# Hybrid transformer layer: gated and differential attention, cross attention, product-key experts

A Trainium2 kernel in raw Bass, and a series of changes to it. Each change is traced through the code, then its result is given.

Weights stream from HBM as a sequence of 1568 units: the sync queue loads pairs into four `raw` slots, ScalarE's `hi` copies each unit into one of four `w_hi` slots, VectorE's `lo` subtracts to form `w_lo`, and TensorE multiplies both parts into PSUM. The counts `raw_in`, `hi_done`, `lo_done` and `used` order this chain, and ScalarE and VectorE run `LEAD` = 3 units ahead of TensorE. Attention heads, norms, transposes and expert selection are slotted between units at fixed steps `r`, handed from engine to engine by semaphores of their own. The expert part runs in two halves of 64 keys: gates for both are built in the first half, and those of the second are saved by GpSimd DMAs from `gate_st` to `later_gates` and loaded back into `arena` at `W`. Activations and gates are then multiplied into coefficients for the output products.

## The inputs

The reference program's inputs, by name, type and shape:

~~~text
x: float32 [1, 256, 2048]
mem: float32 [1, 256, 2048]
norm_mix_g: float32 [1, 2048]
w_in: float32 [1, 2048, 5120]
sgu_norm_g: float32 [1, 8, 128]
sgu_w: float32 [1, 8, 128, 128]
sgu_b: float32 [1, 8, 128]
q_norm_g: float32 [1, 64]
k_norm_g: float32 [1, 64]
lambda_q1: float32 [1, 64]
lambda_k1: float32 [1, 64]
lambda_q2: float32 [1, 64]
lambda_k2: float32 [1, 64]
diff_subln_g: float32 [1, 128]
rel_bias: float32 [32, 8]
w_out: float32 [1, 2048, 2048]
norm_cross_g: float32 [1, 2048]
norm_mem_g: float32 [1, 2048]
w_cq: float32 [1, 2048, 2048]
w_ckv: float32 [1, 2048, 4096]
cq_norm_g: float32 [1, 512]
ck_norm_g: float32 [1, 512]
w_co: float32 [1, 2048, 2048]
norm_ffn_g: float32 [1, 2048]
peer_wq: float32 [1, 2048, 2048]
peer_keys: float32 [1, 8, 2, 128, 128]
peer_u: float32 [1, 16384, 2048]
peer_v: float32 [1, 16384, 2048]
~~~

## The kernel

This version passes the check below. Parts that the changes do not touch are left out, as marked.

~~~python
from contextlib import ExitStack
import concourse.bass as bass
from concourse import mybir
ALU = mybir.AluOpType
ACT = mybir.ActivationFunctionType
AX = mybir.AxisListType
F32 = mybir.dt.float32
F32R = mybir.dt.float32r
U32 = mybir.dt.uint32
ds = bass.ds
P = 128
D = 2048
KC = D // P
TT = 2
TOK = TT * P
EPS = 1e-6
NB = 512
SUB = 512
SLOTS = 4
SMALLS = 14
FREE = 650
LEAD = 3
SGU_H, SGU_D = 8, 128
DIFF_H, DIFF_D, DIFF_V = 8, 64, 128
CROSS_H = 4
CROSS_D = D // CROSS_H
CH = CROSS_D // P
PH, NK, TOPK = 8, 128, 16
HALF = NK // 2
LAM_INIT = 0.2
NEG = -1.0e30
LOW = -3.0e38
BLK = KC
N_IN, N_CKV, N_OUT, N_CQ, N_CO, N_PQ = 10, 8, 4, 4, 4, 4
U_IN = 0
U_CKV = U_IN + N_IN * BLK
U_OUT = U_CKV + N_CKV * BLK
U_CQ = U_OUT + N_OUT * BLK
U_CO = U_CQ + N_CQ * BLK
U_PQ = U_CO + N_CO * BLK
U_U = [U_PQ + N_PQ * BLK, 0]
U_V = [U_U[0] + HALF * 4, 0]
U_U[1] = U_V[0] + HALF * 4
U_V[1] = U_U[1] + HALF * 4
U_END = U_V[1] + HALF * 4
ITS = HALF // 2
TPI = 16
PLAIN = ITS - TOK // TPI - 1
HOT = 4
MT = 0
Z = 8192
ZW = 5120
ZU, ZV, ZQ, ZK, ZVD = 0, 1024, 2048, 3072, 4096
MEM = 18432
SG, WS = 22528, 23552
KV = 18432
H = 26624
BI = 30720
KT = 8192
CQ = 12288
QT = 16384
XN = 8192
KEYS = 30720
PQ = 18432
PQT = 22528
CAND, EQ = 22528, 24576
PK = 26624
G = 0
W = 16384
R = G + HALF // 2 * TOK
SPITCH = 384
def at_least(eng, sem, value):
    if not isinstance(value, int) or value > 0:
        eng.wait_ge(sem, value)
class Steps:
    def __init__(self, eng, sem):
        self.eng, self.sem, self.n = eng, sem, 0
    def done(self, ins):
        ins.then_inc(self.sem, 1)
        self.n = self.n + 1
        return self.n
    def upto(self, n):
        self.eng.wait_ge(self.sem, n)
    def settle(self):
        self.eng.wait_ge(self.sem, self.n)
    def run(self, ins):
        self.done(ins)
        self.settle()
def hybrid_layer(nc, x, mem, w_in, w_ckv, w_out, w_cq, w_co, peer_wq, peer_u, peer_v, peer_keys, mix_g, mem_g,
                 cross_g, ffn_g, sgu_g, sgu_w, sgu_b, q_g, k_g, lambdas, subln_g, rel_bias, bucket_of, cq_g, ck_g, out):
    ctx = ExitStack()
    with ctx:
        def sb(name, shape, dt=F32):
            return ctx.enter_context(nc.sbuf_tensor(name, shape, dt))
        def sem(name):
            return ctx.enter_context(nc.semaphore(name))
        with nc.sbuf_tensor("m_hi", [P, KC, TOK], F32R) as m_hi, nc.sbuf_tensor("m_lo", [P, KC, TOK], F32R) as m_lo:
            pass
        arena = sb("arena", [P, 32768])
        with ExitStack() as late:
            def lsb(name, shape, dt=F32):
                return late.enter_context(nc.sbuf_tensor(name, shape, dt))
# ... lines 103 to 105 left out
            with nc.sbuf_tensor("gate_st", [P, 2, 8, HALF], F32) as gate_st:
# ... lines 107 to 152 left out
        def mix_chunks(a, i):
            return a[:].rearrange("p (s h) t -> p s h t", s=2)[:, :, ds(i, 1), :].rearrange("p s o t -> p s (o t)")
        def pk(col, m):
            return arena[:, PK + col + P * m:PK + col + P * (m + 1)]
        def pk_gate(m):
            return pk(3328, m)
# ... lines 159 to 174 left out
        ps = [ctx.enter_context(nc.psum_tensor(f"ps{i}", [P, 512], F32)) for i in range(8)]
# ... lines 176 to 181 left out
        TURNS = ("x", "mem", "mix", "h1", "ck", "cq", "oc", "h2", "h2n", "pq")
# ... lines 183 to 197 left out
        qk_scaled, qk_turned, qk_ready = sem("qk_scaled"), sem("qk_turned"), sem("qk_ready")
        score_ps, logit_ready, prob_ready = sem("score_ps"), sem("logit_ready"), sem("prob_ready")
        a_ready, aT_ps, aT_ready = sem("a_ready"), sem("aT_ps"), sem("aT_ready")
        o_ps, o_rms, o_ready = sem("o_ps"), sem("o_rms"), sem("o_ready")
        sgu_out, u_staged = sem("sgu_out"), sem("u_staged")
        kc_ready, x_rms = sem("kc_ready"), sem("x_rms")
        x_score, x_max, x_prob, x_rsum = sem("x_score"), sem("x_max"), sem("x_prob"), sem("x_rsum")
        x_pT, x_pT_out, x_o, x_o_out = sem("x_pT"), sem("x_pT_out"), sem("x_o"), sem("x_o_out")
        xn_ready = sem("xn_ready")
        keys_in, h_saved = sem("keys_in"), sem("h_saved")
        sc_ps, sc_out = sem("sc_ps"), sem("sc_out")
        gate_in, gate_exp, picks_ready = sem("gate_in"), sem("gate_exp"), sem("picks_ready")
        gelu_done = sem("gelu_done")
        hot_ready, gate_ps, gate_out = sem("hot_ready"), sem("gate_ps"), sem("gate_out")
        gates_saved = [sem(f"gates_saved{b}") for b in range(2)]
        gates_back = sem("gates_back")
        coef, coef_hi, coef_ready = sem("coef"), sem("coef_hi"), sem("coef_ready")
        acc_out, res_in, stored = sem("acc_out"), sem("res_in"), sem("stored")
        scratch = nc.dram_tensor("toeplitz_rows", [DIFF_H, SPITCH], F32, kind="Internal").ap()
        shifted = nc.dram_tensor("toeplitz_copies", [DIFF_H, P, SPITCH], F32, kind="Internal").ap()
        later_gates = nc.dram_tensor("later_gates", [P, TOK * HALF], F32, kind="Internal").ap()
        x_t = x.rearrange("(t p) d -> p t d", p=P)
        mem_t = mem.rearrange("(t p) d -> p t d", p=P)
        out_t = out.rearrange("(t p) d -> p t d", p=P)
        block = ctx.enter_context(nc.Block())
        @block.sync
        def _(sp):
            def tile(u, src, row):
                s = (u // 2) % SLOTS
                if u >= 2 * SLOTS:
                    sp.wait_ge(lo_done, u - 2 * SLOTS + 2)
                sp.dma_start(raw[:, s], src[row].rearrange("p (a n) -> p a n", a=2)).then_inc(raw_in[s], 16)
            def tiles(u0, src, row0, count):
                with sp.Fori(0, count // SLOTS) as i:
                    for s in range(SLOTS):
                        sp.wait_ge(lo_done, i * (2 * SLOTS) + (u0 + 2 * s - 2 * SLOTS + 2))
                        sp.dma_start(raw[:, s], src[ds(i * SLOTS + (row0 + s), 1)]
                                     .rearrange("o p (a n) -> p (o a) n", a=2)).then_inc(raw_in[s], 16)
# ... lines 236 to 266 left out
        def _(pool):
# ... lines 268 to 285 left out
            pool.wait_ge(bias_in, 16)
            pool.affine_select(out=bias, in_=bias, compare_op=ALU.is_ge, fill=NEG, base=P,
                               pattern=[[0, DIFF_H], [-1, TOK]], channel_multiplier=1).then_inc(masked, 1)
            pool.wait_ge(sgu_out, 1)
            with pool.Fori(0, DIFF_H) as i:
                pool.wait_ge(qk_turned, i + 1)
                pool.tensor_copy(u_st, z[:, :, ds(i * P + ZU, P)]).then_inc(u_staged, 1)
            pool.wait_ge(added, N_OUT + N_CO)
            pool.dma_start(out_t, xh).then_inc(h_saved, 16)
            pool.wait_ge(h_saved, 16)
            with pool.Fori(0, TOK // TPI) as i:
                for b in range(2):
                    pool.wait_ge(gate_out, i * 4 + (2 * b + 2))
                    pool.dma_start(later_gates[:, ds(i * (TPI * HALF) + 8 * b * HALF, 8 * HALF)],
                                   gate_st[:, b].rearrange("p a b -> p (a b)")).then_inc(gates_saved[b], 16)
            for half in range(2):
                if half:
                    pool.wait_ge(coef, HALF)
                    for b in range(2):
                        pool.wait_ge(gates_saved[b], 16 * TOK // TPI)
                    with pool.Fori(0, TOK // TPI) as i:
                        pool.wait_ge(used, i * 8 + U_U[1])
                        pool.dma_start(arena[:, ds(i * (TPI * HALF) + W, TPI * HALF)],
                                       later_gates[:, ds(i * (TPI * HALF), TPI * HALF)]).then_inc(gates_back, 16)
                pool.wait_ge(coef_ready, half * HALF + HALF // 2 + 16)
                pool.dma_start(res, out_t).then_inc(res_in, 16)
                for n in range(8):
                    s, m = n // 2, n % 2
                    pool.wait_ge(acc_out, half * 8 + n + 1)
                    pool.dma_start(out_t[:, m, s * NB:(s + 1) * NB], res[:, m, s * NB:(s + 1) * NB]).then_inc(stored, 16)
                pool.wait_ge(stored, 128 * (half + 1))
        @block.scalar
        def _(act):
            st_ = Steps(act, act_step)
            def hi(u):
                act.wait_ge(raw_in[u % 8 // 2], 16 * (u // 8 + 1))
                at_least(act, used, u - 3)
                act.activation(w_hi[:, u % 4], raw[:, u % 8 // 2, u % 2], ACT.Copy).then_inc(hi_done, 1)
            def hi_loop(i, per, u0, r):
                s = (r % 8) // 2
                act.wait_ge(raw_in[s], i * (2 * per) + 16 * ((u0 + r) // 8 + 1))
                act.wait_ge(used, i * per + (u0 + r - 3))
                act.activation(w_hi[:, r % 4], raw[:, s, r % 2], ACT.Copy).then_inc(hi_done, 1)
            def copy_block(u_end, parity, dst, scale, func=ACT.Copy):
                act.wait_ge(used, u_end)
                for m in range(TT):
                    ins = act.activation(dst(m), ps[2 * parity + m][:], func, scale=scale(m))
                ins.then_inc(evac, 1)
            def turn_part(t, j, bank, gain, dst=a_hi):
                act.wait_ge(turned[t], j + 1)
                if gain is None:
                    ins = act.activation(dst[:, 2 * j:2 * j + 2, :], ps[bank][:].rearrange("p (a b) -> p a b", a=2), ACT.Copy)
                else:
                    for kk in range(2):
                        k = 2 * j + kk
                        ins = act.activation(dst[:, k, :], ps[bank][:, kk * TOK:(kk + 1) * TOK], ACT.Copy,
                                             scale=gains[:, gain, k:k + 1])
                ins.then_inc(turn_hi[t], 1)
            def turn_whole(t, j, bank, dst, gain):
                act.wait_ge(turned[t], j + 1)
                for kk in range(2):
                    ins = act.activation(dst(kk), ps[bank][:, kk * TOK:(kk + 1) * TOK], ACT.Copy, scale=gain(kk))
                ins.then_inc(turn_out[t], 1)
            def square(n, m, src, junk_):
                st_.run(act.activation(junk_, src[:, m], ACT.Square, accum_out=ss[:, 2 * n + m:2 * n + m + 1]))
            def root(n):
                act.activation(rs[:, 2 * n:2 * n + 2], ss[:, 2 * n:2 * n + 2], ACT.Sqrt, bias=eps[:, 0:1],
                               scale=1.0 / D).then_inc(sums, 1)
            act.wait_ge(gain_in, 16)
            act.wait_ge(consts, 4)
            for j in range(3):
                turn_part("x", j, 4 + j % 4, 0)
                hi(j)
            for b in range(N_IN):
                for r in range(BLK):
                    hi(U_IN + b * BLK + r + LEAD)
                    if b == 0 and r % 2 == 0 and 2 <= r <= 10:
                        turn_part("x", r // 2 + 2, 4 + (r // 2 + 2) % 4, 0)
                    if b == 0 and r in (11, 13):
                        if r == 11:
                            for s in range(SLOTS):
                                act.wait_ge(x_in[s], 16)
                        square(0, (r - 11) // 2, xh, z[:, 0, 0:D])
                    if b == 0 and r == 14:
                        root(0)
                    if b == 1 and r == 2:
                        act.wait_ge(small_in, 16 * SMALLS)
# ... lines 373 to 388 left out
                                       bias=eps[:, 0:1], scale=1.0 / DIFF_D).then_inc(grp_root, 1)
                    if b == 6 and r == 2:
                        act.wait_ge(lam_sum, 2)
                        act.activation(lam[:, 2:4], lam[:, 0:2], ACT.Exp).then_inc(lam_exp, 1)
                if b == 0:
                    act.wait_ge(rstds, 1)
                copy_block(U_IN + (b + 1) * BLK, b % 2, lambda m: z[:, m, b * NB:(b + 1) * NB], lambda m: rs[:, m:m + 1],
                           ACT.Gelu if b < 4 else ACT.Copy)
            act_n0 = st_.n
            def head(i, odd):
                h = i * 2 + odd
                st_.n = i * 4 + (2 * odd + act_n0)
                for r in range(BLK):
                    hi_loop(i, 2 * BLK, U_CKV, odd * BLK + r + LEAD)
                    if r == 1:
                        act.wait_ge(qk_turned, h + 1)
                        for c in range(2):
                            rows = slice(64 * c, 64 * c + 64)
                            act.activation(qz[rows, c], ps[4][rows, 0:TOK], ACT.Copy, scale=qkg[rows, 0:1])
                        act.activation(kz, ps[4][:, TOK:2 * TOK], ACT.Copy, scale=qkg[:, 1:2]).then_inc(qk_ready, 1)
                    if r == 2:
                        act.activation(sm[:, 2, 15:16], eps[:], ACT.Exp)
                    if r == 4:
                        for qt in range(TT):
                            kn = P * (qt + 1)
                            act.wait_ge(logit_ready, i * 4 + (2 * odd + qt + 1))
                            for c in range(2):
                                ins = act.activation(logit[:, qt, c, 0:kn], logit[:, qt, c, 0:kn], ACT.Exp,
                                                     bias=sm[:, 0, 2 * qt + c:2 * qt + c + 1],
                                                     accum_out=sm[:, 1, 2 * qt + c:2 * qt + c + 1])
                            ins.then_inc(prob_ready, 1)
                    if r == 9:
                        act.wait_ge(aT_ps, h + 1)
                        act.activation(aT, ps[4][:, 0:3 * P].rearrange("p (a b) -> p a b", a=3), ACT.Copy).then_inc(aT_ready, 1)
                    if r == 11:
                        act.wait_ge(o_ps, h + 1)
                        for m in range(TT):
# ... lines 426 to 433 left out
                copy_block(i * (2 * BLK) + (U_CKV + (odd + 1) * BLK), odd, lambda m: kv[:, m, ds(h * NB, NB)],
                           lambda m: rs[:, 2 + m:3 + m])
            with act.Fori(0, DIFF_H // 2) as i:
                for odd in range(2):
                    head(i, odd)
# ... lines 439 to 463 left out
            for b in range(N_OUT):
                for r in range(BLK):
                    hi(U_OUT + b * BLK + r + LEAD)
                    if b and r in (3, 5):
                        turn_part("h1", 2 * (b - 1) + r // 4, 6 + r // 4, 2, m_hi)
# ... lines 469 to 476 left out
            for b in range(N_CQ):
                for r in range(BLK):
                    hi(U_CQ + b * BLK + r + LEAD)
                    if b == 0:
                        if r in (3, 5):
# ... lines 482 to 492 left out
            for b in range(N_CO):
                for r in range(BLK):
                    hi(U_CO + b * BLK + r + LEAD)
                    if b == 0:
                        cross(CROSS_H - 1, r)
# ... lines 498 to 508 left out
            for b in range(N_PQ):
                for r in range(BLK):
                    hi(U_PQ + b * BLK + r + LEAD)
                    if b == 0:
                        if r in (3, 5):
# ... lines 514 to 519 left out
                    else:
                        peer_queries(b - 1, r)
                    if b == 1 and r % 2:
                        turn_part("h2n", r // 2, 6 + r // 2 % 2, 3)
                if b == 0:
                    act.wait_ge(rstds, 4)
                copy_block(U_PQ + (b + 1) * BLK, b % 2, lambda m: pq[:, m, b * NB:(b + 1) * NB], lambda m: rs[:, 6 + m:7 + m])
            def activations(i, half, it0, tokens, after=None):
                def gelu(jl):
                    act.wait_ge(used, i * 8 + (U_U[half] + 8 * it0 + 4 * (jl + 1)))
                    act.activation(arena[:, ds(i * (2 * TOK) + (G + (2 * it0 + jl) * TOK), TOK)], ps[jl][:, 0:TOK],
                                   ACT.Gelu).then_inc(gelu_done, 1)
                def gates(g):
                    act.wait_ge(gate_ps, i * TPI + (HOT + HOT * (g + 1)))
                    at_least(act, gates_saved[g // 2], i * 16)
                    src = ps[2 + g][:].rearrange("p (t j) -> p t j", j=NK)
                    act.activation(arena[:, ds(i * (TPI * HALF) + (W + HOT * g * HALF), HOT * HALF)]
                                   .rearrange("p (t j) -> p t j", j=HALF), src[:, :, 0:HALF], ACT.Copy)
                    act.activation(gate_st[:, g // 2, HOT * (g % 2):HOT * (g % 2 + 1), :], src[:, :, HALF:NK],
                                   ACT.Copy).then_inc(gate_out, 1)
                for r in range(8):
                    if isinstance(i, int):
                        hi(U_U[half] + 8 * (it0 + i) + r + LEAD)
                    else:
                        hi_loop(i, 8, U_U[half] + 8 * it0, r + LEAD)
                    if after:
                        after(r)
                    if r == 5:
                        gelu(0)
                    if tokens and r in (3, 5, 7):
                        gates(r // 2 - 1)
                gelu(1)
                if tokens:
                    gates(3)
            def coefficient_hi(half, j, parity):
                act.wait_ge(coef, half * HALF + j + 1)
                if half == 0 and j == 0:
                    for b in range(2):
                        act.wait_ge(gates_saved[b], 16 * TOK // TPI)
                act.wait_ge(used, U_V[half] + 4 * (j - 1) if j else U_U[half])
                act.activation(c_hi[:, parity], arena[:, ds(j * TOK + G, TOK)], ACT.Copy).then_inc(coef_hi, 1)
            def gate_exponentials(r):
                if r == 1:
                    for m in range(TT):
                        act.wait_ge(gate_in, m + 1)
                        act.activation(pk_gate(m), pk_gate(m), ACT.Exp).then_inc(gate_exp, 1)
            for half in range(2):
                if half == 0:
                    activations(0, 0, 0, 0, after=lambda r: peer_queries(N_PQ - 1, r))
                    with act.Fori(1, PLAIN - 1) as i:
                        activations(i, 0, 0, 0)
                    activations(PLAIN - 1, 0, 0, 0, after=gate_exponentials)
                    act.wait_ge(h_saved, 16)
                    activations(0, 0, PLAIN, TPI)
                    with act.Fori(1, TOK // TPI) as i:
                        activations(i, 0, PLAIN, TPI)
                else:
                    with act.Fori(0, ITS // 2) as i:
                        activations(i, 1, 0, 0)
                    act.wait_ge(stored, 128)
                    with act.Fori(ITS // 2, ITS - 1) as i:
                        activations(i, 1, 0, 0)
                activations(ITS - 1, half, 0, 0, after=lambda r: coefficient_hi(half, 0, 0) if r == 4 else None)
                with act.Fori(0, ITS - 1) as i:
                    for r in range(8):
                        hi_loop(i, 8, U_V[half], r + LEAD)
                        if r == 1:
                            act.wait_ge(coef, i * 2 + (half * HALF + 2))
                            act.wait_ge(used, i * 8 + U_V[half])
                            act.activation(c_hi[:, 1], arena[:, ds(i * (2 * TOK) + (G + TOK), TOK)], ACT.Copy).then_inc(coef_hi, 1)
                        if r == 5:
                            act.wait_ge(coef, i * 2 + (half * HALF + 3))
                            act.wait_ge(used, i * 8 + (U_V[half] + 4))
                            act.activation(c_hi[:, 0], arena[:, ds(i * (2 * TOK) + (G + 2 * TOK), TOK)], ACT.Copy).then_inc(coef_hi, 1)
                for r in range(8):
                    u = U_V[half] + 8 * (ITS - 1) + r + LEAD
                    if u < U_END:
                        hi(u)
                    if r == 1:
                        coefficient_hi(half, HALF - 1, 1)
        @block.vector
        def _(dve):
            st_ = Steps(dve, dve_step)
            TTT, TS, STT = dve.tensor_tensor, dve.tensor_scalar, dve.scalar_tensor_tensor
            def lo(u):
                if u < U_END:
                    dve.wait_ge(hi_done, u + 1)
                    TTT(w_lo[:, u % 4], raw[:, u % 8 // 2, u % 2], w_hi[:, u % 4].bitcast(F32), ALU.subtract).then_inc(lo_done, 1)
            def lo_loop(i, per, u0, r):
                dve.wait_ge(hi_done, i * per + (u0 + r + 1))
                TTT(w_lo[:, r % 4], raw[:, (r % 8) // 2, r % 2], w_hi[:, r % 4].bitcast(F32), ALU.subtract).then_inc(lo_done, 1)
            def turn_rest(t, j, bank, gain, dhi=a_hi, dlo=a_lo):
                dve.wait_ge(turn_hi[t], j + 1)
                src = ps[bank][:]
                if gain is None:
                    ins = TTT(dlo[:, 2 * j:2 * j + 2, :], src.rearrange("p (a b) -> p a b", a=2),
                              dhi[:, 2 * j:2 * j + 2, :].bitcast(F32), ALU.subtract)
                else:
                    for kk in range(2):
                        k = 2 * j + kk
                        ins = STT(dlo[:, k, :], src[:, kk * TOK:(kk + 1) * TOK], gains[:, gain, k:k + 1],
                                  dhi[:, k, :].bitcast(F32), ALU.mult, ALU.subtract)
                ins.then_inc(turn_out[t], 1)
            def reciprocal_rms(n):
                dve.wait_ge(sums, n + 1)
                dve.reciprocal(rs[:, 2 * n:2 * n + 2], rs[:, 2 * n:2 * n + 2]).then_inc(rstds, 1)
            def spread(v, n):
                return v.unsqueeze(2).to_broadcast([P, v.shape[1], n])
            for j in range(3):
                turn_rest("x", j, 4 + j % 4, 0)
                lo(j)
            zv = z[:, :, ZV:ZV + 1024]
            def group_squares(n, src, out_, width):
                m = n % 2
                rows = sq[:, 1024 * m:1024 * (m + 1)]
                if n < 2:
                    st_.run(TTT(rows, src[:, m], src[:, m], ALU.mult))
                else:
                    ins = dve.tensor_reduce(out_[:, m], rows.rearrange("p (g c) -> p g c", c=width), AX.X, ALU.add)
                    if m == 0:
                        st_.run(ins)
                    else:
                        ins.then_inc(grp_sq, 1)
            for b in range(N_IN):
                for r in range(BLK):
                    lo(U_IN + b * BLK + r + LEAD)
                    if b == 0 and r % 2 == 0 and 2 <= r <= 10:
                        turn_rest("x", r // 2 + 2, 4 + (r // 2 + 2) % 4, 0)
# ... lines 648 to 692 left out
                        dve.wait_ge(lam_exp, 1)
                        st_.run(TS(lam[:, 5:6], lam[:, 3:4], LAM_INIT, None, ALU.subtract))
                        st_.run(TTT(lam[:, 4:5], lam[:, 5:6], lam[:, 2:3], ALU.subtract))
            n0 = st_.n
            def head(i, odd):
                h = i * 2 + odd
                st_.n = i * 20 + (10 * odd + n0)
                for t in range(2):
                    src = z[:, :, ds(h * P + (ZQ + 1024 * t), P)].rearrange("p m (c d) -> p m c d", c=2)
                    ins = TTT(qk_st[:, 2 * t:2 * t + 2, :].rearrange("p m (c d) -> p m c d", c=2), src,
                              stg[:, :, ds(h * 2 + 16 * t, 2)].unsqueeze(3).to_broadcast([P, TT, 2, DIFF_D]), ALU.mult)
                ins.then_inc(qk_scaled, 1)
                for r in range(BLK):
                    lo_loop(i, 2 * BLK, U_CKV, odd * BLK + r + LEAD)
                    if r == 3:
                        for qt in range(TT):
                            kn = P * (qt + 1)
                            dve.wait_ge(score_ps, i * 4 + (2 * odd + qt + 1))
                            st_.run(STT(logit[:, qt, :, 0:kn], ps[5 + qt][:, 0:2 * kn].rearrange("p (c k) -> p c k", c=2),
                                        DIFF_D ** -0.5, bias[:, ds(h, 1), TOK - kn:TOK].to_broadcast([P, 2, kn]),
                                        ALU.mult, ALU.add))
                            dve.tensor_reduce(sm[:, 0, 2 * qt:2 * qt + 2], logit[:, qt, :, 0:kn], AX.X, ALU.max,
                                              negate=True).then_inc(logit_ready, 1)
                    if r == 6:
                        for qt in range(TT):
                            kn = P * (qt + 1)
                            s_ = sm[:, 1, 2 * qt:2 * qt + 2]
                            dve.wait_ge(prob_ready, i * 4 + (2 * odd + qt + 1))
                            st_.run(dve.reciprocal(s_, s_))
                            st_.done(TTT(s_[:, 1:2], s_[:, 1:2], lam[:, 4:5], ALU.mult))
                            st_.run(TS(logit[:, qt, 0, 0:kn], logit[:, qt, 0, 0:kn], s_[:, 0:1], None, ALU.mult))
                            STT(logit[:, qt, 0, 0:kn], logit[:, qt, 1, 0:kn], s_[:, 1:2], logit[:, qt, 0, 0:kn],
                                ALU.mult, ALU.add).then_inc(a_ready, 1)
                    if r == 12:
                        dve.wait_ge(o_rms, h + 1)
                        st_.run(dve.reciprocal(sm[:, 1, 8:10], sm[:, 1, 8:10]))
                        st_.run(TTT(o_st, ps[5][:, 0:TOK].rearrange("p (m d) -> p m d", m=TT), spread(sm[:, 1, 8:10], DIFF_V), ALU.mult))
                        TTT(o_st, o_st, subg[:].unsqueeze(1).to_broadcast([P, TT, DIFF_V]), ALU.mult).then_inc(o_ready, 1)
# ... lines 731 to 735 left out
            dve.wait_ge(masked, 2)
            with dve.Fori(0, DIFF_H // 2) as i:
                for odd in range(2):
                    head(i, odd)
            st_.n = n0 + 10 * DIFF_H
            def add_block(u_end, b):
                dve.wait_ge(used, u_end)
                for m in range(TT):
                    v = xh[:, m, b * NB:(b + 1) * NB]
                    ins = TTT(v, ps[2 * (b % 2) + m][:], v, ALU.add)
                ins.then_inc(added, 1)
# ... lines 747 to 766 left out
            for b in range(N_OUT):
                for r in range(BLK):
                    lo(U_OUT + b * BLK + r + LEAD)
                    if b and r in (3, 5):
                        turn_rest("h1", 2 * (b - 1) + r // 4, 6 + r // 4, 2, m_hi, m_lo)
# ... lines 772 to 791 left out
            for b in range(N_CQ):
                for r in range(BLK):
                    lo(U_CQ + b * BLK + r + LEAD)
                    if b == 0:
                        if r in (3, 5):
# ... lines 797 to 801 left out
            for b in range(N_CO):
                for r in range(BLK):
                    lo(U_CO + b * BLK + r + LEAD)
                    if b == 0:
                        cross(CROSS_H - 1, r)
# ... lines 807 to 832 left out
            for b in range(N_PQ):
                for r in range(BLK):
                    lo(U_PQ + b * BLK + r + LEAD)
                    if b == 0:
                        if r in (3, 5):
# ... lines 838 to 848 left out
                    if b >= 2 and r % 2 == 0:
                        pick_keys(b - 2, r // 2)
            last_plain = U_U[0] + 8 * (PLAIN - 1)
            nxt, debt = [U_U[0]], [0]
            def stream_to(u):
                while nxt[0] <= u:
                    lo(nxt[0] + LEAD)
                    nxt[0] += 1
            def beside(columns, instructions=1):
                debt[0] += columns + 80 * instructions
                while debt[0] >= FREE:
                    debt[0] -= FREE
                    if nxt[0] < last_plain:
                        stream_to(nxt[0])
# ... lines 863 to 910 left out
            def hot_rows(i, tk):
                s = tk % HOT
                dve.wait_ge(gate_ps, i * TPI + (tk + 1))
                col = ds(i * TPI + tk, 1)
                TS(hot1[:, s], iota[:], pickT[:, 0, col], pickT[:, 2, col], ALU.is_equal, ALU.mult)
                TS(hot2[:, s], iota[:], pickT[:, 1, col], None, ALU.is_equal).then_inc(hot_ready, 1)
            gates_by_key = ar(W, TOK, HALF).rearrange("p t j -> p j t")
            acts = ar(G, HALF, TOK)
            def product(half, j):
                v = acts[:, ds(j, 1), :]
                TTT(v, v, gates_by_key[:, ds(j, 1), :], ALU.mult).then_inc(coef, 1)
            def remainder(half, j, parity):
                dve.wait_ge(coef_hi, j + (half * HALF + 1))
                TTT(c_lo[:, parity:parity + 1], acts[:, ds(j, 1), :], c_hi[:, parity:parity + 1].bitcast(F32),
                    ALU.subtract).then_inc(coef_ready, 1)
# ... lines 926 to 932 left out
            for half in range(2):
                if half:
                    for r in range(8):
                        lo(U_U[1] + r + LEAD)
                        if r < 5:
                            add_sums(0, r + 3)
                    with dve.Fori(1, ITS - 1) as i:
                        for r in range(8):
                            lo_loop(i, 8, U_U[1], r + LEAD)
                else:
                    with dve.Fori(0, TOK // TPI) as i:
                        for r in range(8):
                            hot_rows(i, 2 * r)
                            hot_rows(i, 2 * r + 1)
                            lo_loop(i, 8, U_U[0] + 8 * PLAIN, r + LEAD)
                for r in range(8):
                    lo(U_U[half] + 8 * (ITS - 1) + r + LEAD)
                    if r == 3:
                        if half:
                            dve.wait_ge(gates_back, 16 * TOK // TPI)
                        else:
                            dve.wait_ge(gate_out, TOK // HOT)
# ... lines 955 to 958 left out
                dve.wait_ge(gelu_done, (half + 1) * HALF)
                with dve.Fori(0, ITS - 1) as i:
                    for r in range(8):
                        lo_loop(i, 8, U_V[half], r + LEAD)
                        if r % 4 == 0:
                            product(half, i * 2 + (1 + r // 4))
                        if r % 4 == 2:
                            remainder(half, i * 2 + (1 + r // 4), 1 - r // 4)
                for r in range(8):
                    lo(U_V[half] + 8 * (ITS - 1) + r + LEAD)
                    if r == 0:
                        product(half, HALF - 1)
# ... lines 971 to 977 left out
        def _(pe):
            def turn(t, j, bank, src):
                for kk in range(2):
                    for m in range(TT):
                        ins = pe.transpose(ps[bank][:, kk * TOK + m * P:kk * TOK + (m + 1) * P], src(m, 2 * j + kk), ident[:])
                ins.then_inc(turned[t], 1)
            def columns_of(v):
                return lambda m, k: v[:, m, k * P:(k + 1) * P]
# ... lines 986 to 993 left out
            def project(i, u0, per, r, bank, ahi=a_hi, alo=a_lo):
                pe.wait_ge(lo_done, i * per + (u0 + r + 1))
                chunk(r % BLK, r, bank, ahi, alo)
            def x_turn(j):
                if j % 2 == 0:
                    pe.wait_ge(x_in[j // 2], 16)
                at_least(pe, turn_out["x"], j - 3)
                turn("x", j, 4 + j % 4, columns_of(xh))
            pe.wait_ge(consts, 4)
            for j in range(3):
                x_turn(j)
            def later_x_turn(r):
                if r % 2 and r < 10:
                    x_turn((r + 1) // 2 + 2)
            def bias_rows(r):
                if r == 0:
                    pe.wait_ge(onehot_in, 32)
                    pe.wait_ge(turn_out["x"], 8)
                    pe.matmul(ps[7][0:8, 0:SPITCH], relb, onehot, start=True, stop=True).then_inc(toep_ps, 1)
# ... lines 1013 to 1031 left out
            def parts_of(t):
                def before(r):
                    if r % 2 == 0:
                        pe.wait_ge(turn_out[t], r // 2 + 1)
                return before
            def memory_turn(r):
                if r % 2 == 0:
                    j = r // 2
                    if j == 0:
                        pe.wait_ge(mem_in, 16)
                        pe.wait_ge(toep_sb, 1)
                    at_least(pe, turn_out["mem"], j - 3)
                    turn("mem", j, 4 + j % 4, columns_of(memr))
            beside = {0: later_x_turn, 1: bias_rows, 2: memory_turn, 6: spatial_gating}
# ... lines 1046 to 1049 left out
            def head(i, odd):
                h = i * 2 + odd
                pe.wait_ge(evac, h + (N_IN - 1))
                for r in range(BLK):
                    pe.wait_ge(lo_done, i * (2 * BLK) + (U_CKV + odd * BLK + r + 1))
                    chunk(r, r, 2 * odd, m_hi, m_lo)
                    if r == 0:
                        pe.wait_ge(qk_scaled, h + 1)
                        for n in range(4):
                            ins = pe.transpose(ps[4][:, n * P:(n + 1) * P], qk_st[:, n], ident[:])
                        ins.then_inc(qk_turned, 1)
                    if r == 2:
                        pe.wait_ge(qk_ready, h + 1)
                        for qt in range(TT):
                            kn = P * (qt + 1)
                            for c in range(2):
                                ins = pe.matmul(ps[5 + qt][:, c * kn:(c + 1) * kn], qz[:, c, qt * P:(qt + 1) * P], kz[:, 0:kn],
                                                start=True, stop=True)
                            ins.then_inc(score_ps, 1)
                    if r == 8:
                        for qt in range(TT):
                            pe.wait_ge(a_ready, i * 4 + (2 * odd + qt + 1))
                            for kt in range(qt + 1):
                                ins = pe.transpose(ps[4][:, (qt + kt) * P:(qt + kt + 1) * P], logit[:, qt, 0, kt * P:(kt + 1) * P], ident[:])
                        ins.then_inc(aT_ps, 1)
                    if r == 10:
                        pe.wait_ge(aT_ready, h + 1)
                        for qt in range(TT):
                            for kt in range(qt + 1):
                                ins = pe.matmul(ps[5][:, qt * DIFF_V:(qt + 1) * DIFF_V], aT[:, qt + kt],
                                                z[:, kt, ds(h * DIFF_V + ZVD, DIFF_V)], start=(kt == 0), stop=(kt == qt))
                        ins.then_inc(o_ps, 1)
                    if r == 14:
                        pe.wait_ge(u_staged, h + 1)
                        pe.wait_ge(o_ready, h + 1)
                        for n in range(4):
                            ins = pe.transpose(ps[7][:, n * P:(n + 1) * P], (u_st if n < 2 else o_st)[:, n % 2], ident[:])
                        ins.then_inc(turned["mix"], 1)
            pe.wait_ge(sgu_out, 1)
            with pe.Fori(0, DIFF_H // 2) as i:
                for odd in range(2):
                    head(i, odd)
            def last_head(r):
                pe.wait_ge(turn_out["mix"], DIFF_H if r % 8 == 7 else DIFF_H - 1)
            def residual_turn(t, b):
                def after(r):
                    if r in (2, 4):
# ... lines 1097 to 1101 left out
            def keys_turn(r):
                residual_turn("h1", 2)(r)
                if r % 2 == 0:
                    j = r // 2
                    if j == 0:
                        pe.wait_ge(kc_ready, 2)
                    at_least(pe, turn_out["ck"], j - 1)
                    turn("ck", j, 4 + j % 2, columns_of(kv))
            pe.wait_ge(evac, N_IN + N_CKV - 1)
# ... lines 1111 to 1176 left out
            def queries_and_turn(r):
                peer_queries(0, r)
                if r % 2 == 0:
                    j = r // 2
                    if j == 0:
                        pe.wait_ge(xn_ready, 2)
                    at_least(pe, turn_out["h2n"], j - 1)
                    turn("h2n", j, 6 + j % 2, columns_of(xn))
            pe.wait_ge(added, N_OUT + 3)
# ... lines 1186 to 1192 left out
            def activations(i, half, it0, tokens, after=None):
                for r in range(8):
                    jl = r // 4
                    if r % 4 == 0:
                        at_least(pe, gelu_done, i * 2 + (half * HALF + 2 * it0 + jl - 1))
                    pe.wait_ge(lo_done, i * 8 + (U_U[half] + 8 * it0 + r + 1))
                    for dd in range(4):
                        k = 4 * (r % 4) + dd
                        o, uh, ul = ps[jl][:, 0:TOK], w_hi[:, r % 4, dd * P:(dd + 1) * P], w_lo[:, r % 4, dd * P:(dd + 1) * P]
                        pe.matmul(o, uh, a_hi[:, k], start=(k == 0), stop=False)
                        pe.matmul(o, uh, a_lo[:, k], start=False, stop=False)
                        ins = pe.matmul(o, ul, a_hi[:, k], start=False, stop=(k == KC - 1))
                    ins.then_inc(used, 1)
                    if after:
                        after(r)
                    for n in range(tokens // 8):
                        tk = r * (tokens // 8) + n
                        if tk % HOT == 0:
                            at_least(pe, gate_out, i * 4 + (tk // HOT - 3))
                        pe.wait_ge(hot_ready, i * TPI + (tk + 1))
                        pe.matmul(ps[2 + tk // HOT][:, (tk % HOT) * NK:(tk % HOT + 1) * NK], hot1[:, tk % HOT], hot2[:, tk % HOT],
                                  start=True, stop=True).then_inc(gate_ps, 1)
# ... lines 1215 to 1235 left out
            for half in range(2):
                if half == 0:
                    activations(0, 0, 0, 0, after=lambda r: peer_queries(N_PQ - 1, r))
                    with pe.Fori(1, PLAIN - 1) as i:
                        activations(i, 0, 0, 0)
                    activations(PLAIN - 1, 0, 0, 0, after=turn_picks)
                    activations(0, 0, PLAIN, TPI)
                    with pe.Fori(1, TOK // TPI) as i:
                        activations(i, 0, PLAIN, TPI)
                else:
                    pe.wait_ge(acc_out, 1)
                    activations(0, 1, 0, 0, after=lambda r: pe.wait_ge(acc_out, 3) if r == 3 else None)
                    with pe.Fori(1, ITS - 1) as i:
                        activations(i, 1, 0, 0)
                    pe.wait_ge(acc_out, 8)
                activations(ITS - 1, half, 0, 0)
                outputs(0, half, True, False)
                with pe.Fori(1, ITS - 1) as i:
                    outputs(i, half, False, False)
                outputs(ITS - 1, half, False, True)
def kernel(**inputs):
    import numpy as np
    import concourse.bacc as bacc
    from concourse import mybir as _mybir
    from concourse.bass_utils import run_bass_kernel_spmd
    a = {k: np.asarray(v) for k, v in inputs.items()}
    def projection(w):
        n = w.shape[1]
        return w.reshape(KC // 2, 2, P, n // NB, NB).transpose(3, 0, 2, 1, 4).reshape(-1, P, 2 * NB)
    def columns(g):
        return g.reshape(-1, P).T
# ... lines 1267 to 1288 left out
    args = {k[3:]: nc.dram_tensor(k, v.shape, _mybir.dt.from_np(v.dtype), kind="ExternalInput").ap() for k, v in arrays.items()}
    out = nc.dram_tensor("out", (TOK, D), _mybir.dt.float32, kind="ExternalOutput").ap()
# ... lines 1291 to 1294 left out
~~~

## The check

Each version is built for the chip and then run in the instruction-level simulator with its race detector on. The run must end, and the outputs must be finite and agree with the reference within bounds. A version can fail by a data race (a PSUM bank conflict among them), a semaphore race, a deadlock, NaN or inf, wrong values, a read of memory that it has not written, or a refusal by the build. The simulator fills memory that was never written with NaN and refuses most reads of bytes that still belong to an earlier tile.

## Change 1, to the kernel above

~~~diff
--- before.py
+++ after.py
@@ -355,7 +355,6 @@
             act.wait_ge(consts, 4)
             for j in range(3):
                 turn_part("x", j, 4 + j % 4, 0)
-                hi(j)
             for b in range(N_IN):
                 for r in range(BLK):
                     hi(U_IN + b * BLK + r + LEAD)
@@ -400,15 +399,15 @@
                 st_.n = i * 4 + (2 * odd + act_n0)
                 for r in range(BLK):
                     hi_loop(i, 2 * BLK, U_CKV, odd * BLK + r + LEAD)
-                    if r == 1:
+                    if r == 0:
                         act.wait_ge(qk_turned, h + 1)
                         for c in range(2):
                             rows = slice(64 * c, 64 * c + 64)
                             act.activation(qz[rows, c], ps[4][rows, 0:TOK], ACT.Copy, scale=qkg[rows, 0:1])
                         act.activation(kz, ps[4][:, TOK:2 * TOK], ACT.Copy, scale=qkg[:, 1:2]).then_inc(qk_ready, 1)
-                    if r == 2:
+                    if r == 1:
                         act.activation(sm[:, 2, 15:16], eps[:], ACT.Exp)
-                    if r == 4:
+                    if r == 3:
                         for qt in range(TT):
                             kn = P * (qt + 1)
                             act.wait_ge(logit_ready, i * 4 + (2 * odd + qt + 1))
~~~

The change drops the `hi(j)` call from ScalarE's three-step prologue and moves three steps of its `head` one `r` earlier: the `qz`/`kz` copies, the dummy `Exp` and the logit exponentials. Two things are to be checked: whether every unit from 0 on gets its `w_hi` copy and the `hi_done` count that `lo` waits for, and whether `qk_turned` can reach `h + 1` with ScalarE waiting at `r == 0`.

`hi(u)` writes `w_hi[:, u % 4]` and adds one to `hi_done`; `lo(u)` waits for `hi_done` at `u + 1` and reads that same slot. With the prologue call gone, ScalarE's first call is `hi(U_IN + b * BLK + r + LEAD)` at `b = r = 0`, which is `hi(3)`. Its `used` threshold is 0, so `at_least` issues no wait; it fills slot 3 and brings `hi_done` to 1. VectorE still runs `lo(0)` after its first `turn_rest`. Unit 3 satisfies that wait, and the subtraction reads `w_hi[:, 0]`, which nothing has written.

The count also stays three short: `lo(1567)` wants 1568 and only 1565 increments exist. That lies at the end of the stream, while the bad read comes at unit 0.

At the second place, `qk_turned` follows TensorE's product for the head's unit 0. VectorE split that unit at `r == 13` of the block before, and it posts `qk_scaled` ahead of its loop. With the prologue's three increments present, neither would need ScalarE past `r == 0`, so the move alone would let that wait end. With them missing, `lo` of the head's unit 2, which precedes `qk_scaled`, would wait for `hi` of unit 5 at ScalarE's `r == 2`, but the run stops long before that. The version breaks at `lo(0)`.

Verdict: it reads memory that it has not written, or goes out of bounds.

Result: the version read memory that it had not written, or went out of bounds.

~~~text
RuntimeError: Attempt to read data for sbuf tensor w_hi (id: 17) accessed memory that's uninitialized
~~~

## Change 2, to the kernel above

~~~diff
--- before.py
+++ after.py
@@ -1066,20 +1066,20 @@
                                 ins = pe.matmul(ps[5 + qt][:, c * kn:(c + 1) * kn], qz[:, c, qt * P:(qt + 1) * P], kz[:, 0:kn],
                                                 start=True, stop=True)
                             ins.then_inc(score_ps, 1)
-                    if r == 8:
+                    if r == 7:
                         for qt in range(TT):
                             pe.wait_ge(a_ready, i * 4 + (2 * odd + qt + 1))
                             for kt in range(qt + 1):
                                 ins = pe.transpose(ps[4][:, (qt + kt) * P:(qt + kt + 1) * P], logit[:, qt, 0, kt * P:(kt + 1) * P], ident[:])
                         ins.then_inc(aT_ps, 1)
-                    if r == 10:
+                    if r == 9:
                         pe.wait_ge(aT_ready, h + 1)
                         for qt in range(TT):
                             for kt in range(qt + 1):
                                 ins = pe.matmul(ps[5][:, qt * DIFF_V:(qt + 1) * DIFF_V], aT[:, qt + kt],
                                                 z[:, kt, ds(h * DIFF_V + ZVD, DIFF_V)], start=(kt == 0), stop=(kt == qt))
                         ins.then_inc(o_ps, 1)
-                    if r == 14:
+                    if r == 13:
                         pe.wait_ge(u_staged, h + 1)
                         pe.wait_ge(o_ready, h + 1)
                         for n in range(4):
~~~

The change moves three TensorE steps of `head` one `r` earlier: the transposes of `logit`, the matmuls with `aT`, and the transposes into `ps[7]`. Two things are to be checked: whether `a_ready`, `aT_ready` and `o_ready` can each be reached from the `used` counts TensorE has posted by its earlier wait, and whether the earlier writes to `ps[4]`, `ps[5]` and `ps[7]` follow the last reads of their previous contents.

Number the units of head `h` from 0. At step `r` ScalarE and VectorE handle unit `r + 3`, and `hi_loop` for it needs `used` to cover units up to `r - 1`. `a_ready` comes from VectorE's `r == 6`, needing units through 5; TensorE waiting at `r == 7` has issued unit 7. `aT_ready` comes from ScalarE's `r == 9`, needing units through 8; TensorE has issued unit 9. `o_ready` comes from VectorE's `r == 12`, needing units through 11; TensorE has issued unit 13, and `o_ps` went out at `r == 9`. All three waits end.

`ps[4]` was last read by the `qz` and `kz` copies; they end in `qk_ready`, which TensorE awaited at `r == 2`. The scores in `ps[5]` are read before `logit_ready`, and `a_ready` follows that through `prob_ready`. The `ps[7]` transposes keep `u_staged` and `o_ready`. The `lo_done` wait now behind them covers unit 14, which VectorE posts at `r == 11`, ahead of `o_ready` at `r == 12`, so the gate stands at the same point.

Verdict: it passes the check.

Result: the version passed the check.

## Change 3, to the kernel above

~~~diff
--- before.py
+++ after.py
@@ -570,15 +570,12 @@
                         activations(i, 0, 0, 0)
                     activations(PLAIN - 1, 0, 0, 0, after=gate_exponentials)
                     act.wait_ge(h_saved, 16)
-                    activations(0, 0, PLAIN, TPI)
-                    with act.Fori(1, TOK // TPI) as i:
-                        activations(i, 0, PLAIN, TPI)
                 else:
-                    with act.Fori(0, ITS // 2) as i:
+                    with act.Fori(0, PLAIN) as i:
                         activations(i, 1, 0, 0)
                     act.wait_ge(stored, 128)
-                    with act.Fori(ITS // 2, ITS - 1) as i:
-                        activations(i, 1, 0, 0)
+                with act.Fori(0, TOK // TPI) as i:
+                    activations(i, half, PLAIN, TPI)
                 activations(ITS - 1, half, 0, 0, after=lambda r: coefficient_hi(half, 0, 0) if r == 4 else None)
                 with act.Fori(0, ITS - 1) as i:
                     for r in range(8):
@@ -625,9 +622,10 @@
                 dve.reciprocal(rs[:, 2 * n:2 * n + 2], rs[:, 2 * n:2 * n + 2]).then_inc(rstds, 1)
             def spread(v, n):
                 return v.unsqueeze(2).to_broadcast([P, v.shape[1], n])
+            for u in range(LEAD):
+                lo(u)
             for j in range(3):
                 turn_rest("x", j, 4 + j % 4, 0)
-                lo(j)
             zv = z[:, :, ZV:ZV + 1024]
             def group_squares(n, src, out_, width):
                 m = n % 2
@@ -704,7 +702,7 @@
                 ins.then_inc(qk_scaled, 1)
                 for r in range(BLK):
                     lo_loop(i, 2 * BLK, U_CKV, odd * BLK + r + LEAD)
-                    if r == 3:
+                    if r == 2:
                         for qt in range(TT):
                             kn = P * (qt + 1)
                             dve.wait_ge(score_ps, i * 4 + (2 * odd + qt + 1))
@@ -713,7 +711,7 @@
                                         ALU.mult, ALU.add))
                             dve.tensor_reduce(sm[:, 0, 2 * qt:2 * qt + 2], logit[:, qt, :, 0:kn], AX.X, ALU.max,
                                               negate=True).then_inc(logit_ready, 1)
-                    if r == 6:
+                    if r == 5:
                         for qt in range(TT):
                             kn = P * (qt + 1)
                             s_ = sm[:, 1, 2 * qt:2 * qt + 2]
~~~

The change has both halves share one ScalarE loop calling `activations(i, half, PLAIN, TPI)`, and on VectorE moves the first three `lo` calls ahead of `turn_rest` and two `head` steps one `r` earlier. Two things are to be checked: whether every `gates` call reads gate products from `ps[2 + g]` and writes `W` and `gate_st` when they are free, and whether VectorE's earlier `score_ps` and `prob_ready` waits can be met.

In half 0 TensorE calls `activations(i, 0, PLAIN, TPI)` and posts `gate_ps`. In half 1 it calls `activations(i, 1, 0, 0)`, so `range(tokens // 8)` is empty and no gate product is made. ScalarE's shared loop still runs `gates(g)` in half 1. Its `gate_ps` thresholds, up to 260, are the ones half 0 already waited for, and `gates_saved` already stands at 256 per half of `gate_st`, so nothing holds it.

The first call, `i = 0`, `g = 0`, writes `arena` columns `W` to `W + 256`. GpSimd's first reload from `later_gates` fills `W` to `W + 1024`, issued once `coef` is 64 and `used` is 1056. GpSimd issues this reload after its own wait for `stored` at 128, so ScalarE's `stored` wait can be met before the reload lands, and only VectorE waits on `gates_back`. Two unordered writers meet in `W`. The stale `ps[2 + g]` values would also spoil the gates, but only in the final comparison.

VectorE's waits can be met: `score_ps` at `r == 2` needs units 0 to 2, split one block earlier, and `prob_ready` needs `logit_ready`, posted at `r == 2`. The race in `W` remains.

Verdict: it fails with a data race.

Result: the version failed with a data race.

~~~text
RaceCondition: Single-core race (core 0)
WRITE(arena) without proper synchronization with prior op WRITE(arena) that updates gates_back to 16, but this WRITE only waited on gates_back >= 0. The prior op is SDMA packets on SWDGE queue 0 (qPoolDynamic) engines 0,1,2,3,4,5,6,7,8,9,10,11,12,13,14,15 (#45 on engine 0).
Prior Instruction I-688 :  PL DMACopy out=[dt.float32@arena_set:R[Pool_tmp_684][[32768, 128], [1, 1024]], R64[Pool_bcreg0_lo:Pool_bcreg0_hi]] in=[dt.float32@later_gates_set:R[Pool_tmp_686][[16384, 128], [1, 1024]], R64[Pool_bcreg0_lo:Pool_bcreg0_hi]] queue=qPoolDynamic mode=Copy oob_is_err=True cce_op=AluOpType.bypass single_packet=False ant_dge_precooked=False  update:S[gates_back]+=16
[cut]
~~~

## Change 4, to the kernel above

~~~diff
--- before.py
+++ after.py
@@ -209,8 +209,7 @@
         gate_in, gate_exp, picks_ready = sem("gate_in"), sem("gate_exp"), sem("picks_ready")
         gelu_done = sem("gelu_done")
         hot_ready, gate_ps, gate_out = sem("hot_ready"), sem("gate_ps"), sem("gate_out")
-        gates_saved = [sem(f"gates_saved{b}") for b in range(2)]
-        gates_back = sem("gates_back")
+        gates_saved, gates_back = sem("gates_saved"), sem("gates_back")
         coef, coef_hi, coef_ready = sem("coef"), sem("coef_hi"), sem("coef_ready")
         acc_out, res_in, stored = sem("acc_out"), sem("res_in"), sem("stored")
         scratch = nc.dram_tensor("toeplitz_rows", [DIFF_H, SPITCH], F32, kind="Internal").ap()
@@ -297,12 +296,11 @@
                 for b in range(2):
                     pool.wait_ge(gate_out, i * 4 + (2 * b + 2))
                     pool.dma_start(later_gates[:, ds(i * (TPI * HALF) + 8 * b * HALF, 8 * HALF)],
-                                   gate_st[:, b].rearrange("p a b -> p (a b)")).then_inc(gates_saved[b], 16)
+                                   gate_st[:, b].rearrange("p a b -> p (a b)")).then_inc(gates_saved, 16)
             for half in range(2):
                 if half:
                     pool.wait_ge(coef, HALF)
-                    for b in range(2):
-                        pool.wait_ge(gates_saved[b], 16 * TOK // TPI)
+                    pool.wait_ge(gates_saved, 16 * TOK // 8)
                     with pool.Fori(0, TOK // TPI) as i:
                         pool.wait_ge(used, i * 8 + U_U[1])
                         pool.dma_start(arena[:, ds(i * (TPI * HALF) + W, TPI * HALF)],
@@ -531,7 +529,7 @@
                                    ACT.Gelu).then_inc(gelu_done, 1)
                 def gates(g):
                     act.wait_ge(gate_ps, i * TPI + (HOT + HOT * (g + 1)))
-                    at_least(act, gates_saved[g // 2], i * 16)
+                    at_least(act, gates_saved, i * 32 + 16 * (g // 2 - 1))
                     src = ps[2 + g][:].rearrange("p (t j) -> p t j", j=NK)
                     act.activation(arena[:, ds(i * (TPI * HALF) + (W + HOT * g * HALF), HOT * HALF)]
                                    .rearrange("p (t j) -> p t j", j=HALF), src[:, :, 0:HALF], ACT.Copy)
@@ -554,8 +552,7 @@
             def coefficient_hi(half, j, parity):
                 act.wait_ge(coef, half * HALF + j + 1)
                 if half == 0 and j == 0:
-                    for b in range(2):
-                        act.wait_ge(gates_saved[b], 16 * TOK // TPI)
+                    act.wait_ge(gates_saved, 16 * TOK // 8)
                 act.wait_ge(used, U_V[half] + 4 * (j - 1) if j else U_U[half])
                 act.activation(c_hi[:, parity], arena[:, ds(j * TOK + G, TOK)], ACT.Copy).then_inc(coef_hi, 1)
             def gate_exponentials(r):
~~~

The change replaces the two `gates_saved` semaphores, one per half of `gate_st`, with a single semaphore that both saving DMAs increment, and rewrites the waits as combined counts. Two things are to be checked: whether `i * 32 + 16 * (g // 2 - 1)` proves that the last save from `gate_st[:, g // 2]` has landed, and whether `16 * TOK // 8` equals the full count of all saves to `later_gates`.

GpSimd issues the saves in the order (0, b=0), (0, b=1), (1, b=0) and on, each adding 16 to the single `gates_saved`. Between two saves it waits only for `gate_out`, never for the earlier save. For `g` of 0 or 1 in trip `i`, the threshold is `32 * i - 16`, which is 16 in trip 1. It is meant to show that save (0, b=0) has read `gate_st[:, 0]`. Save (0, b=1) needs `gate_out >= 4`, which `gates(3)` of trip 0 posts, and that call stands before `gates(0)` of trip 1.

So both saves can be in flight at that wait. The Trainium skill's DMA page says the 16 engines each post +1 independently, and that early completions of a second DMA on the same semaphore can fill the count for the first. A count of 16 can mix engines of both, so ScalarE may overwrite `gate_st[:, 0]` while its save is still reading it.

The full count holds: 16 trips of two saves give 32 × 16 = 512, and `16 * TOK // 8` is 512. The wait in `gates` is still ambiguous.

Verdict: it fails with a semaphore race.

Result: the version failed with a semaphore race.

~~~text
SemaphoreRace: Activation (I-11837) waits for semaphore $200 gates_saved >= 16, which can be met by Pool (I-635) (incremented it to 16) and also by Pool (I-643) (incremented it to 32): on hardware the wait may pass after either.
~~~

## Change 5, to the kernel above

~~~diff
--- before.py
+++ after.py
@@ -351,11 +351,12 @@
             def root(n):
                 act.activation(rs[:, 2 * n:2 * n + 2], ss[:, 2 * n:2 * n + 2], ACT.Sqrt, bias=eps[:, 0:1],
                                scale=1.0 / D).then_inc(sums, 1)
+            for u in range(LEAD):
+                hi(u)
             act.wait_ge(gain_in, 16)
             act.wait_ge(consts, 4)
             for j in range(3):
                 turn_part("x", j, 4 + j % 4, 0)
-                hi(j)
             for b in range(N_IN):
                 for r in range(BLK):
                     hi(U_IN + b * BLK + r + LEAD)
@@ -400,15 +401,15 @@
                 st_.n = i * 4 + (2 * odd + act_n0)
                 for r in range(BLK):
                     hi_loop(i, 2 * BLK, U_CKV, odd * BLK + r + LEAD)
-                    if r == 1:
+                    if r == 0:
                         act.wait_ge(qk_turned, h + 1)
                         for c in range(2):
                             rows = slice(64 * c, 64 * c + 64)
                             act.activation(qz[rows, c], ps[4][rows, 0:TOK], ACT.Copy, scale=qkg[rows, 0:1])
                         act.activation(kz, ps[4][:, TOK:2 * TOK], ACT.Copy, scale=qkg[:, 1:2]).then_inc(qk_ready, 1)
-                    if r == 2:
+                    if r == 1:
                         act.activation(sm[:, 2, 15:16], eps[:], ACT.Exp)
-                    if r == 4:
+                    if r == 3:
                         for qt in range(TT):
                             kn = P * (qt + 1)
                             act.wait_ge(logit_ready, i * 4 + (2 * odd + qt + 1))
~~~

The change runs ScalarE's first three `hi` calls before its `gain_in` and `consts` waits, and moves the `qz`/`kz` copies, the dummy `Exp` and the logit exponentials one `r` earlier in `head`. Two things are to be checked: whether `qk_turned` can reach `h + 1` from the units split before ScalarE's wait at `r == 0`, and whether `logit_ready` can be posted while ScalarE waits at `r == 3`.

At `r == 0` ScalarE has already split unit 3 of the head. TensorE posts `qk_turned` after unit 0, which needs `evac` at `h + 9`, that unit's `lo_done`, and `qk_scaled`. ScalarE has made `h + 10` `copy_block` calls on entering head `h`. VectorE handled unit 0 at `r == 13` of the block before, needed nothing past unit 2 to finish that block, and posts `qk_scaled` before its loop. So the count arrives. Rewriting `qz` and `kz` is safe: ScalarE passed `logit_ready` of the previous head, which follows the score products that read them.

At `r == 3` ScalarE issues unit 6 before it waits; that needs `used` through unit 2, whose splits the previous block posted. VectorE's logit step, at its own `r == 3`, needs only that unit and `score_ps`. TensorE posts `score_ps` at `r == 2` after `qk_ready`, now given at `r == 0`. Both `logit_ready` increments then follow without ScalarE.

In the prologue, `hi(0)` to `hi(2)` wait only on `raw_in`, since their `used` thresholds are negative, and they read neither gains nor constants.

Verdict: it passes the check.

Result: the version passed the check.

## Change 6, to the kernel above

~~~diff
--- before.py
+++ after.py
@@ -625,9 +625,10 @@
                 dve.reciprocal(rs[:, 2 * n:2 * n + 2], rs[:, 2 * n:2 * n + 2]).then_inc(rstds, 1)
             def spread(v, n):
                 return v.unsqueeze(2).to_broadcast([P, v.shape[1], n])
+            for u in range(LEAD):
+                lo(u)
             for j in range(3):
                 turn_rest("x", j, 4 + j % 4, 0)
-                lo(j)
             zv = z[:, :, ZV:ZV + 1024]
             def group_squares(n, src, out_, width):
                 m = n % 2
@@ -704,7 +705,7 @@
                 ins.then_inc(qk_scaled, 1)
                 for r in range(BLK):
                     lo_loop(i, 2 * BLK, U_CKV, odd * BLK + r + LEAD)
-                    if r == 3:
+                    if r == 2:
                         for qt in range(TT):
                             kn = P * (qt + 1)
                             dve.wait_ge(score_ps, i * 4 + (2 * odd + qt + 1))
@@ -713,7 +714,7 @@
                                         ALU.mult, ALU.add))
                             dve.tensor_reduce(sm[:, 0, 2 * qt:2 * qt + 2], logit[:, qt, :, 0:kn], AX.X, ALU.max,
                                               negate=True).then_inc(logit_ready, 1)
-                    if r == 6:
+                    if r == 5:
                         for qt in range(TT):
                             kn = P * (qt + 1)
                             s_ = sm[:, 1, 2 * qt:2 * qt + 2]
~~~

The change runs VectorE's first three `lo` calls before the three prologue `turn_rest` calls, and moves the logit and probability steps of its `head` one `r` earlier. Two things are to be checked: whether `hi_done` can reach 3 without any `turn_out["x"]` increment from VectorE, and whether `score_ps` and `prob_ready` can be reached from the `lo_done` counts posted before VectorE's waits at `r == 2` and `r == 5`.

ScalarE's prologue alternates `turn_part("x", j, ...)` and `hi(j)`. `turn_part` waits for `turned["x"]` at `j + 1`. TensorE's `x_turn(j)` waits on `turn_out["x"]` only through `at_least(pe, turn_out["x"], j - 3)`, which issues nothing for `j` of 0 to 2. The three turns use banks 4, 5 and 6, so none reuses a bank. The `hi` calls have negative `used` thresholds. `hi_done` therefore reaches 3 while VectorE has turned nothing, and the three `lo` calls complete ahead of `turn_rest`.

In `head`, VectorE at `r == 2` has posted units through 5. TensorE's scores at `r == 2` need unit 2 and `qk_ready`. ScalarE gives `qk_ready` at `r == 1`, after splitting unit 4, which needs only unit 0 in `used`. `score_ps` is thus reachable.

At `r == 5` VectorE first runs `lo_loop` for unit 8. ScalarE splits unit 8 at its `r == 5`, after issuing the exponentials of `r == 4`, and those wait on `logit_ready`, posted by VectorE at `r == 2`. `prob_ready` needs nothing further from VectorE, so no circle forms.

Verdict: it passes the check.

Result: the version passed the check.
